# A change to a kernel

A Trainium2 kernel in raw Bass. Each change is traced through the code before it is run; then its result is given, and at the end why.

## The inputs

From the reference program:

~~~python
D_MODEL = 2048
BATCH = 1
SEQ = 256
DEPTH = 1
DEC_BATCH = 8
DEC_SEQ = 8
PAST_LEN = 2048
PAGE_SIZE = 128
D_MIX = 2 * D_MODEL
D_SSM = D_MIX // 2
D_CONV = D_MIX - D_SSM
SSD_HEAD_DIM = 64
SSD_HEADS = D_SSM // SSD_HEAD_DIM
SSD_GROUPS = 4
SSD_REP = SSD_HEADS // SSD_GROUPS
SSD_STATE = 128
SSD_CONV_W = 4
SSD_CHUNK = 128
D_XBC = D_SSM + 2 * SSD_GROUPS * SSD_STATE
CONF_CONV_W = 31
D_FF = 4 * D_MODEL
Z_END = D_SSM
XBC_END = Z_END + D_XBC
DT_END = XBC_END + SSD_HEADS
N_IN = DT_END + 2 * D_CONV
EPS = 1e-6
kernel_name = "hymba_ssd_conformer_sandwich_decoder_step"
_drawn_inputs = setup_inputs
def setup_inputs(seed: int = 0) -> dict:
    key = jax.random.key(seed)
    ks = jax.random.split(key, 24)
    nrm = lambda k, s, sc: jax.random.normal(k, s, jnp.float32) * sc
    dt0 = jnp.exp(jax.random.uniform(ks[8], (DEPTH, SSD_HEADS), jnp.float32) * (math.log(0.1) - math.log(0.001)) + math.log(0.001))
    dt_bias = dt0 + jnp.log(-jnp.expm1(-dt0))
    a_log = jnp.log(jax.random.uniform(ks[9], (DEPTH, SSD_HEADS), jnp.float32, 1.0, 16.0))
    return {
        "x_prompt": nrm(ks[0], (BATCH, SEQ, D_MODEL), 1.0),
        "x_sample": nrm(ks[1], (DEC_BATCH, DEC_SEQ, D_MODEL), 1.0),
        "state_ssm": nrm(ks[2], (DEPTH, DEC_BATCH, SSD_HEADS, SSD_HEAD_DIM, SSD_STATE), 0.3),
        "state_ssd_conv": nrm(ks[3], (DEPTH, DEC_BATCH, SSD_CONV_W - 1, D_XBC), 1.0),
        "state_conformer_conv": nrm(ks[4], (DEPTH, DEC_BATCH, CONF_CONV_W - 1, D_CONV), 0.5),
        "w_in": nrm(ks[5], (DEPTH, D_MODEL, N_IN), D_MODEL ** -0.5),
        "ssd_conv_w": nrm(ks[6], (DEPTH, SSD_CONV_W, D_XBC), SSD_CONV_W ** -0.5),
        "ssd_conv_b": nrm(ks[7], (DEPTH, D_XBC), 0.02),
        "dt_bias": dt_bias,
        "a_log": a_log,
        "d_skip": 1.0 + nrm(ks[10], (DEPTH, SSD_HEADS), 0.1),
        "ssd_norm_w": 1.0 + nrm(ks[11], (DEPTH, D_SSM), 0.05),
        "conf_conv_w": nrm(ks[12], (DEPTH, CONF_CONV_W, D_CONV), CONF_CONV_W ** -0.5),
        "conf_conv_b": nrm(ks[13], (DEPTH, D_CONV), 0.02),
        "conf_norm_w": 1.0 + nrm(ks[14], (DEPTH, D_CONV), 0.05),
        "conf_norm_b": nrm(ks[15], (DEPTH, D_CONV), 0.02),
        "w_out": nrm(ks[16], (DEPTH, D_MIX, D_MODEL), D_MIX ** -0.5),
        "norm_pre_mix": 1.0 + nrm(ks[17], (DEPTH, D_MODEL), 0.05),
        "norm_post_mix": 1.0 + nrm(ks[18], (DEPTH, D_MODEL), 0.05),
        "norm_pre_mlp": 1.0 + nrm(ks[19], (DEPTH, D_MODEL), 0.05),
        "norm_post_mlp": 1.0 + nrm(ks[20], (DEPTH, D_MODEL), 0.05),
        "w_up": nrm(ks[21], (DEPTH, D_MODEL, D_FF), D_MODEL ** -0.5),
        "w_down": nrm(ks[22], (DEPTH, D_FF, D_MODEL), D_FF ** -0.5),
    }
def setup_inputs(seed=0):
    import zlib
    import numpy as np
    out = dict(_drawn_inputs(seed))
    spreads = {}
    factors = {'conf_conv_b': 3.335, 'conf_norm_b': 6.93}
    for name, (base, spread) in spreads.items():
        noise = np.random.default_rng([zlib.crc32(name.encode()), seed]).standard_normal(out[name].shape)
        drawn = base * np.exp(spread * noise) if base else spread * noise
        out[name] = __import__('jax').numpy.asarray(drawn.astype(out[name].dtype))
    for name, factor in factors.items():
        out[name] = (out[name] * factor).astype(out[name].dtype)
    return out
~~~

## The kernel

This version passes the check below. Parts that the changes do not touch are left out, as marked.

~~~python
from contextlib import ExitStack
import numpy as np
import concourse.bass as bass
from concourse import mybir
F32 = mybir.dt.float32
F32R = mybir.dt.float32r
BF16 = mybir.dt.bfloat16
ALU = mybir.AluOpType
ACT = mybir.ActivationFunctionType
ds = bass.ds
P = 128
D = 2048
NT = D // P
SEQ = 256
NB, DS = 8, 8
TOK = SEQ + NB * DS
HEADS, HD, GROUPS, STATE = 32, 64, 4, 128
D_XBC = D + 2 * GROUPS * STATE
NX = D_XBC // P
# ... lines 20 to 24 left out
PEXT = HALO + SEQ
SEXT = HALO + DS
VLEN = PEXT + NB * SEXT
XPEXT = XHALO + SEQ
XSEXT = XHALO + DS
XLEN = XPEXT + NB * XSEXT
VNEW = HALO + NB * DS
XNEW = XHALO + NB * XHALO
# ... lines 33 to 44 left out
class Steps:
    def __init__(self, sem):
        self.sem, self.at, self.made = sem, 0, 0
    def inc(self, ins):
        ins.then_inc(self.sem, 1)
        self.at = self.at + 1
        self.made += 1
        return self.at
# ... lines 53 to 59 left out
def build(nc, x_prompt, x_sample, state_ssm, state_ssd_conv, state_conf, w_in, ssd_conv_w, ssd_conv_b,
# ... lines 61 to 63 left out
    with ExitStack() as ctx:
# ... lines 65 to 87 left out
        xb = place("xb", [P, NX, TOK], at=ar + NT * VLEN)
# ... lines 89 to 92 left out
        sst = place("sst", [NB * XHALO, D_XBC], at=ar + 15360)
# ... lines 94 to 101 left out
        bm = place("bm", [P, NB, P], at=sc + 1024)
        xd = place("xd", [P, 3, P], at=sc + 2048)
        xdd = place("xdd", [P, 3, P], at=sc + 2432)
        h0t = place("h0t", [P, NB, P], at=sc + 2816)
        pst = place("pst", [P, P], at=sc + 3840)
        s0s = place("s0s", [P, P], at=sc + 3968)
# ... lines 108 to 127 left out
        blk = place("blk", [P, NB])
# ... lines 129 to 135 left out
        xs = place("xs", [P, NX, NB * XHALO])
# ... lines 137 to 155 left out
        h0 = place("h0", [P, 2, NB, P], at=sm + 640)
        hout = place("hout", [P, NB, P], at=sm + 2688)
        ecb = place("ecb", [P, 192], at=sm + 3712)
        hts = place("hts", [P, P], at=sm + 3904)
        ysum = place("ysum", [P, TOK], at=sm + 4032)
        gss = place("gss", [P, GROUPS, TOK], at=sm + 4352)
# ... lines 162 to 175 left out
        ps = ctx.enter_context(nc.psum_tensor("ps", [P, 8, 512], F32))
# ... lines 177 to 183 left out
        dve_step, pool_step = sem("dve_step"), sem("pool_step")
# ... lines 185 to 215 left out
        h0_trans, h0t_ready, pstart_done, hts_ready = (
            sem("h0_trans"), sem("h0t_ready"), sem("pstart_done"), sem("hts_ready"))
        selt_ready, cb_masked, span_done = sem("selt_ready"), sem("cb_masked"), sem("span_done")
        ecb_mm, ecb_ready, st_done, hnew_done, pst_done, y_done, y_read, g_done = (
            sem("ecb_mm"), sem("ecb_ready"), sem("st_done"), sem("hnew_done"), sem("pst_done"),
# ... lines 221 to 243 left out
        def v_sample(t, n, lo, hi):
            return vx[:, ds(t, n), PEXT:VLEN].rearrange("p n (b j) -> p n b j", b=NB)[:, :, :, lo:hi]
        def v_sample1(t, lo, hi):
            return vx[:, t, PEXT:VLEN].rearrange("p (b j) -> p b j", b=NB)[:, :, lo:hi]
        def seqs(ap):
            return ap.rearrange("p (b j) -> p b j", b=NB)
# ... lines 250 to 257 left out
        def _(sp):
            sp.dma_start(xn[0:NB * DS, 2, :], x_sample.rearrange("b s d -> (b s) d")).then_inc(x_in[2], 16)
# ... lines 260 to 337 left out
        def _(pool):
# ... lines 339 to 349 left out
            v = st.inc(pool.memset(blk[:], 1.0))
# ... lines 351 to 358 left out
            third = seqs(mtri[:, SEQ:TOK])
            v = st.inc(pool.affine_select(out=third, in_=third, compare_op=ALU.is_ge, fill=0.0, base=64,
                                          pattern=[[DS, NB], [1, DS]], channel_multiplier=-1))
            pool.wait_ge(pool_step, v)
            pool.affine_select(out=third, in_=third, compare_op=ALU.is_ge, fill=0.0, base=-64,
                               pattern=[[-DS, NB], [0, DS]], channel_multiplier=1)
            for part in range(3):
                v = st.inc(pool.affine_select(out=sel[:], in_=sel[:], compare_op=ALU.not_equal, fill=1.0,
# ... lines 367 to 369 left out
            v = st.inc(pool.affine_select(out=blk[:], in_=blk[:], compare_op=ALU.is_ge, fill=0.0, base=-64,
                                          pattern=[[-DS, NB]], channel_multiplier=1))
            pool.wait_ge(pool_step, v)
            pool.affine_select(out=blk[:], in_=blk[:], compare_op=ALU.is_ge, fill=0.0, base=64 + DS - 1,
                               pattern=[[DS, NB]], channel_multiplier=-1).then_inc(consts, 1)
# ... lines 375 to 387 left out
            def gather_v(i):
# ... lines 389 to 392 left out
                pool.tensor_copy(vst[:, :, 0:HALO], v_prompt(2 * i, 2, SEQ, PEXT))
# ... lines 394 to 396 left out
            def store_v(i):
                pool.wait_ge(vtok_ready, i + 1)
                pool.dma_start(p_cc[0, 0, :, ds(256 * i, 256)], vtok[0:HALO, :]).then_inc(vout, 16)
                pool.dma_start(s_cc[0, :, HALO - DS:HALO, ds(256 * i, 256)], vtok[HALO:VNEW, :]
                               ).then_inc(vout, 16)
            def sum_tile(j):
# ... lines 403 to 405 left out
                pool.tensor_tensor(msum[:, 0:SEQ], msum[:, 0:SEQ], vx[:, j, 0:SEQ], ALU.add)
                st.inc(pool.tensor_tensor(seqs(msum[:, SEQ:TOK]), seqs(msum[:, SEQ:TOK]),
                                          v_sample1(j, 0, DS), ALU.add))
# ... lines 409 to 434 left out
            pool.dma_start(s_cc[0, :, 0:HALO - DS, :], state_conf[0, :, DS:HALO, :]).then_inc(old_rows, 16)
# ... lines 436 to 490 left out
            def square_tile(i, j):
# ... lines 492 to 494 left out
                if j == 0:
                    st.inc(pool.tensor_tensor(gss[:, i, :], g, g, ALU.mult))
                    return
                v = st.inc(pool.tensor_tensor(sqp[:], g, g, ALU.mult))
                pool.wait_ge(pool_step, v)
                plain()
                st.inc(pool.tensor_tensor(gss[:, i, :], gss[:, i, :], sqp[:], ALU.add))
# ... lines 502 to 515 left out
            v = st.inc(pool.memset(acc2[:], 0.0))
            pool.wait_ge(pool_step, v)
            def square_pair(t0):
                plain()
                v = st.inc(pool.tensor_tensor(sq2[:], mix[:, ds(t0, 2), :], mix[:, ds(t0, 2), :], ALU.mult))
                pool.wait_ge(pool_step, v)
                plain()
                v = st.inc(pool.tensor_tensor(acc2[:], acc2[:], sq2[:], ALU.add))
# ... lines 524 to 529 left out
            pool.tensor_tensor(acc2[:, 0, :], acc2[:, 0, :], acc2[:, 1, :], ALU.add).then_inc(acc_done, 1)
            pool.wait_ge(rms_mm, 2)
            v = st.inc(pool.memset(acc2[:], 0.0))
            pool.wait_ge(pool_step, v)
            for r in range(7):
                pool.wait_ge(read_dve, 32 + r + 1)
                v = st.inc(pool.tensor_tensor(sq2[:], ya[:, 2 * r:2 * r + 2, :], ya[:, 2 * r:2 * r + 2, :],
                                              ALU.mult))
                pool.wait_ge(pool_step, v)
                v = st.inc(pool.tensor_tensor(acc2[:], acc2[:], sq2[:], ALU.add))
                pool.wait_ge(pool_step, v)
            pool.tensor_tensor(acc2[:, 0, :], acc2[:, 0, :], acc2[:, 1, :], ALU.add).then_inc(acc_done, 1)
# ... lines 542 to 545 left out
        def _(act):
# ... lines 547 to 550 left out
            def split(pair, kq, width=256):
# ... lines 552 to 554 left out
                act.activation(whi[:, kq, :, 0:width], raw[:, kq, :, 0:width], ACT.Copy).then_inc(hi_done, 1)
# ... lines 556 to 560 left out
            for r, c in enumerate((2, 0, 1)):
                n = P if c < 2 else NB * DS
# ... lines 563 to 570 left out
                if r == 0:
                    act.wait_ge(pmx_trans, 1)
                    act.activation(pmx[:], ps[:, 4, 480:480 + NT], ACT.Copy).then_inc(pmx_done, 1)
# ... lines 574 to 578 left out
            def first_halves(h):
                if h == 0:
                    act.wait_ge(raw_ready[0], 16)
                act.activation(whi[:, 0, 2 * h:2 * h + 2, :], raw[:, 0, 2 * h:2 * h + 2, :], ACT.Copy
                               ).then_inc(first_hi if h == 0 else hi_done, 1)
            def x_hi(t):
                act.activation(ahi[:, t, :], ps[:, 4 + t % 4, 0:TOK], ACT.Copy, scale=pmx[:, t:t + 1]
                               ).then_inc(ahi_done, 1)
            def x_keep(t):
                act.activation(xt0[:, t, :], ps[:, 4 + t % 4, 0:TOK], ACT.Copy).then_inc(x_copied, 1)
# ... lines 589 to 608 left out
            def conv_states(batch):
                act.wait_ge(xt_stored, 16)
                act.wait_ge(dt_mm, 1)
                for t in range(2 * batch, 2 * batch + 2):
                    act.wait_ge(cst_trans, t + 1)
                    act.activation(v_sample1(t, 0, HALO), ps[:, 7 - 3 * (t % 2), 0:NB * HALO].rearrange(
                        "p (b j) -> p b j", b=NB), ACT.Copy).then_inc(cst_done, 1)
            def xconv_states(h):
                act.wait_ge(sst_trans, h + 1)
                act.activation(xs[:, 12 * h:12 * h + 12, :], ps[:, 5, 0:288].rearrange("p (t r) -> p t r", t=12),
                               ACT.Copy).then_inc(sst_done, 1)
            def dt_part(c):
# ... lines 621 to 633 left out
                if c == 7:
                    act.wait_ge(dt_trans, 1)
                    act.activation(tcol[:], ps[:, 4, 0:288].rearrange("p (c r) -> p c r", c=3), ACT.Copy
# ... lines 637 to 642 left out
            def v_rows(i):
# ... lines 644 to 646 left out
                act.activation(vtok[:], ps[0:VNEW, 5, 0:256], ACT.Copy).then_inc(vtok_ready, 1)
            def conv_begin(j):
# ... lines 649 to 651 left out
                act.activation(vacc()[:, 0:SEQ], vx[:, j, k:k + SEQ], ACT.Identity, scale=w, bias=b)
                act.activation(seqs(vacc()[:, SEQ:TOK]), v_sample1(j, k, k + DS), ACT.Identity, scale=w,
# ... lines 654 to 679 left out
            act.activation(par[:, :, R_CONV:R_CONV + TAPS].rearrange("p t r -> p r t"),
                           ps[:, 5, 0:TAPS * NT].rearrange("p (r t) -> p r t", t=NT), ACT.Copy)
            act.activation(par[:, :, R_VEC:NROW].rearrange("p t r -> p r t"),
                           ps[:, 6, 0:P].rearrange("p (r t) -> p r t", t=NT), ACT.Copy)
            act.activation(sw[:].rearrange("p t r -> p r t"),
                           ps[:, 6, P:P + (XTAPS + 1) * NX].rearrange("p (r t) -> p r t", t=NX), ACT.Copy
                           ).then_inc(par_done, 1)
            act.wait_ge(dt_mm, 1)
            act.activation(dsum[:], ps[:, 4, 0:TOK], ACT.Copy).then_inc(dt_copied, 1)
# ... lines 689 to 692 left out
            def xbc_evac(i, p):
# ... lines 694 to 698 left out
                buf = xe[:, p, :, XPEXT:XLEN].rearrange("p n (b j) -> p n b j", b=NB)
                act.activation(buf[:, :, :, 0:XHALO],
                               xs[:, ds(4 * i + 2 * p, 2), :].rearrange("p n (b j) -> p n b j", b=NB), ACT.Copy)
                act.activation(xe[:, p, :, XHALO:XPEXT], ps[:, 2 * p:2 * p + 2, 0:SEQ], ACT.Copy)
                act.activation(buf[:, :, :, XHALO:XSEXT],
                               ps[:, 2 * p:2 * p + 2, SEQ:TOK].rearrange("p n (b j) -> p n b j", b=NB),
                               ACT.Copy).then_inc(read_act, 1)
# ... lines 706 to 711 left out
            def xbc_silu(i, p):
                act.wait_ge(xconv_done, 2 * i + p + 1)
                for n in range(2):
                    t = 4 * i + 2 * p + n
                    act.activation(xb[:, t, 0:SEQ], xacc(n)[:, 0:SEQ], ACT.Silu)
                    last = act.activation(seqs(xb[:, t, SEQ:TOK]), seqs(xacc(n)[:, XPEXT:XLEN])[:, :, 0:DS],
                                          ACT.Silu)
                last.then_inc(xb_done, 1)
            def x_rows(i):
# ... lines 721 to 723 left out
                act.activation(xtok[:], ps[0:XNEW, 5, :], ACT.Copy).then_inc(xtok_ready, 1)
# ... lines 725 to 762 left out
            def square_group(gg):
                act.wait_ge(cent_done, gg + 1)
                if gg == 3:
                    act.wait_ge(sq_added, 1)
                buf = sqb[gg if gg < 3 else 1]
                act.activation(buf[:, :, 0:SEQ], v_prompt(4 * gg, 4, 0, SEQ), ACT.Square)
                for n in range(4):
                    last = act.activation(seqs(buf[:, n, SEQ:TOK]), v_sample1(4 * gg + n, 0, DS), ACT.Square)
                last.then_inc(sq_ready, 1)
            z(0)
            with act.Fori(1, 3) as i:
                z(i)
            def conf_silu(gg):
                act.wait_ge(cn_done, gg + 1)
                for t in range(4 * gg, 4 * gg + 4):
                    w, b = par[:, t, R_NW:R_NW + 1], par[:, t, R_NB:R_NB + 1]
                    tile = cf[:, t, :]
                    last = act.activation(tile, tile, ACT.Silu, bias=b, scale=w)
                last.then_inc(silu_done, 1)
            act.wait_ge(vout, 2 * 16 * 8)
            act.wait_ge(xout, 2 * 16 * 6)
            for c in range(8):
                ahead(Q_Z, 3, c)
                if c == 2:
                    square_group(0)
                    square_group(1)
                if c == 3:
                    square_group(2)
                    square_group(3)
                    expect_root()
                if c == 5:
                    act.wait_ge(sq_used, 1)
                    root(rb[:], ps[:, 5, 0:TOK])
                if c == 6:
                    z_silu(3, 0)
            conf_silu(0)
            conf_silu(1)
            z_silu(3, 1)
            conf_silu(2)
            def load_h0(T, slot):
                act.dma_start(h0[:, slot], state_ssm[0].rearrange("b (t e) p n -> (e p) t b n", e=2)[:, T]
                              ).then_inc(h0_in[slot], 16)
            def store_h(T):
                act.wait_ge(hnew_done, T + 1)
                act.dma_start(s_ssm[0].rearrange("b (t e) p n -> (e p) t b n", e=2)[:, T], hout[:]
                              ).then_inc(hout_out, 16)
# ... lines 809 to 821 stand in the diff
                act.wait_ge(gn_mm, g + 1)
                act.activation(gss[:, g, :], ps[:, 5, 0:TOK], ACT.Copy).then_inc(gn_kept, 1)
            def gate_root(g):
                act.wait_ge(gn_kept, g + 1)
                act.activation(gss[:, g, :], gss[:, g, :], ACT.Sqrt, bias=eps[:, 0:1], scale=float(GROUPS)
                               ).then_inc(rooted, 1)
            def gate_hi(g):
                act.wait_ge(gn_done, g + 1)
                for t in range(4 * g, 4 * g + 4):
                    act.activation(ghi[:, t, :], zg[:, t, :], ACT.Copy, scale=par[:, t, R_SSD:R_SSD + 1]
                                   ).then_inc(ghi_done, 1)
            def wc(i, final=False):
                for j in range(4):
                    T = 4 * i + j
                    first = isinstance(i, int) and i == 0 and j == 0
                    ahead(Q_WC, i, 2 * j)
                    if j == 0:
                        act.wait_ge(bt_trans, i + 1)
                        act.activation(btok[:], ps[:, 4, 0:384].rearrange("p (c n) -> p c n", c=3), ACT.Copy
                                       ).then_inc(btok_ready, 1)
                    if first:
# ... lines 843 to 849 stand in the diff
                                   ).then_inc(h0t_ready, 1)
                    if not first:
                        act.wait_ge(hnew_done, T)
                    if not (final and j == 3):
                        load_h0(T + 1, (j + 1) % 2)
                    if j == 0 and i >= 2:
                        gate_hi(i - 2)
# ... lines 857 to 869 stand in the diff
                        act.activation(mix[:, ds(4 * i + 2 * p, 2), :], gemm_bank(0), ACT.Copy
                                       ).then_inc(read_act, 1)
                    if j == 1 and i >= 1:
                        gate_root(i - 1)
                    store_h(T)
            act.wait_ge(dt_ready, 1)
            act.wait_ge(xb_done, 12)
            act.wait_ge(msum_done, 1)
            load_h0(0, 0)
            act.wait_ge(cn_done, 4)
            for i in range(3):
                wc(i)
            wc(3, final=True)
            ahead(Q_WS, 0, 0)
            gate_hi(2)
            for c in range(1, 4):
                ahead(Q_WS, 0, c)
            gate_keep(3)
            gate_root(3)
            ahead(Q_WS, 0, 4)
            gate_hi(3)
            for c in range(5, 8):
                ahead(Q_WS, 0, c)
            with act.Fori(1, 4) as i:
                for c in range(8):
                    ahead(Q_WS, i, c)
            expect_root()
            ahead(Q_MLP, 0, 0)
            for n in range(2):
                act.wait_ge(mix_last, n + 1)
                act.activation(sqm[:, n, :], mix[:, NT - 2 + n, :], ACT.Square).then_inc(sqm_done, 1)
            act.wait_ge(rms_mm, 1)
            root(q1[:], ps[:, 4, 0:TOK])
            ahead(Q_MLP, 0, 1)
            def square_x1(g):
                act.activation(sqx[:, 4 * g:4 * g + 4, :], mix[:, 4 * g:4 * g + 4, :], ACT.Square
                               ).then_inc(sqx_done, 1)
            for t in range(NT):
                act.wait_ge(xp_done, t + 1)
                act.activation(ahi[:, t, :], mix[:, t, :], ACT.Copy, scale=par[:, t, R_PREMLP:R_PREMLP + 1]
                               ).then_inc(ahi_done, 1)
                if t % 4 == 3:
# ... lines 912 to 916 left out
            def hidden(q, i, p):
# ... lines 918 to 921 left out
                act.activation(hhi[:, ds(4 * i + 2 * p, 2), :], hs[:], ACT.Copy).then_inc(hhi_done, 1)
# ... lines 923 to 927 left out
            def scaled(t):
                act.activation(yw[t // 12][:, t % 12, :], ya[:, t, :], ACT.Copy,
                               scale=par[:, t, R_POSTMLP:R_POSTMLP + 1]).then_inc(yw_done, 1)
            def keep_rows(g):
                act.wait_ge(x1_trans, g + 1)
                act.activation(yo[:, 0:2, 512 * g:512 * g + 512], ps[:, 4:6, :], ACT.Copy)
                rows, col = slice(64 * (g % 2), 64 * (g % 2) + 64), 1024 * (g // 2)
                act.activation(yo[rows, 2, col:col + 512], ps[0:64, 6, :], ACT.Copy).then_inc(x1_rows, 1)
# ... lines 936 to 948 left out
            def down(q, i, last=False):
                for c in range(8):
                    if not (last and c >= 6):
                        ahead(q_down(q), i, c)
                    if c % 4 == 3 and isinstance(q, int) and q == 0:
                        p = c // 4
                        act.wait_ge(weights_used, 4 * (q_down(q) + 2 * i + p) + 4)
                        act.activation(ya[:, ds(4 * i + 2 * p, 2), :], gemm_bank(p), ACT.Copy
# ... lines 957 to 988 left out
            for k, (g, c) in enumerate(OUT_BLOCKS):
                if c == 1:
                    act.wait_ge(out_done, k + 1)
                    act.dma_start(y_prompt[0, P:SEQ, 512 * g:512 * g + 512], yo[:, 1, 512 * g:512 * g + 512]
# ... lines 993 to 1001 left out
        def _(dve):
            st = Steps(dve_step)
# ... lines 1004 to 1012 left out
            dve.memset(xn[NB * DS:P, 2, :], 0.0).then_inc(xs_done, 1)
# ... lines 1014 to 1017 left out
            for r, c in enumerate((2, 0, 1)):
                n = P if c < 2 else NB * DS
# ... lines 1020 to 1059 left out
            dve.tensor_tensor(dfold[:], ident[:, 0:2 * HEADS], ident[:, 2 * HEADS:P], ALU.add).then_inc(fold_step, 1)
            dve.wait_ge(fold_step, 1)
            dve.tensor_tensor(dfold[:, 0:HEADS], dfold[:, 0:HEADS], dfold[:, HEADS:2 * HEADS], ALU.add
                              ).then_inc(fold_done, 1)
            def chain(ins):
                dve.wait_ge(dve_step, st.inc(ins))
# ... lines 1066 to 1068 left out
            def dt_part(c):
                if c == 0:
# ... lines 1071 to 1078 left out
                    chain(dve.memset(seqs(hw[:, CUM, SEQ:TOK])[:, :, 0:1], 0.0))
                if c == 1:
                    dve.wait_ge(dt_act, 2)
                    chain(dve.tensor_scalar(row(A), row(E), 2.0, None, ALU.add))
# ... lines 1083 to 1086 left out
                if c == 2:
                    for n in (15, 13, 11, 9, 7, 5, 3):
                        chain(dve.scalar_tensor_tensor(out=row(A), in0=row(A), scalar=1.0 / n, in1=row(S2),
                                                       op0=ALU.add, op1=ALU.mult))
                if c == 3:
                    chain(dve.scalar_tensor_tensor(out=row(A), in0=row(A), scalar=1.0, in1=row(E),
                                                   op0=ALU.add, op1=ALU.mult))
                    chain(dve.scalar_tensor_tensor(out=row(X), in0=row(A), scalar=2.0, in1=row(DTE),
                                                   op0=ALU.mult, op1=ALU.add))
                    chain(dve.tensor_scalar(row(A), row(X), dcol[:, 1:2], -1.0, ALU.mult, ALU.mult))
                    chain(dve.tensor_tensor_scan(out=row(E), data0=row(CUM), data1=row(A), initial=0.0,
                                                 op0=ALU.mult, op1=ALU.add))
# ... lines 1099 to 1103 left out
                    dve.tensor_tensor(seqs(hw[:, DL, SEQ:TOK]),
                                      seqs(hw[:, E, SEQ:TOK])[:, :, DS - 1:DS].to_broadcast([HEADS, NB, DS]),
                                      seqs(hw[:, E, SEQ:TOK]), ALU.subtract).then_inc(dt_dve, 1)
# ... lines 1107 to 1125 left out
            def make_v(i):
                dve.wait_ge(weights_used, 8 if isinstance(i, int) and i == 0 else 4 * (Q_GLU + 2 * i + 1) + 4)
                dve.wait_ge(read_act, i + 1)
                dve.tensor_tensor(v_prompt(2 * i, 2, HALO, PEXT), ps[:, 2:4, 0:SEQ], sg[:, :, 0:SEQ], ALU.mult)
                for n in range(2):
                    last = dve.tensor_tensor(v_sample1(2 * i + n, HALO, SEXT), seqs(ps[:, 2 + n, SEQ:TOK]),
                                             seqs(sg[:, n, SEQ:TOK]), ALU.mult)
# ... lines 1133 to 1136 left out
            def conv(j, c):
# ... lines 1138 to 1141 left out
                acc = (vacc()[:, 0:SEQ], seqs(vacc()[:, SEQ:TOK]))
                for k in range(CUTS[c] - 1, CUTS[c + 1] - 1, -1):
                    src = (vx[:, j, k:k + SEQ], v_sample1(j, k, k + DS))
                    for s in range(2):
                        if k < TAPS - 2:
                            dve.wait_ge(dve_step, part_at[s])
                        ins = dve.scalar_tensor_tensor(
                            out=acc[s] if k else src[s], in0=src[s], scalar=par[:, j, R_CONV + k:R_CONV + k + 1],
                            in1=acc[s], op0=ALU.mult, op1=ALU.add)
                        if k == 0 and s == 1:
                            ins.then_inc(conv_turn, 1)
                        else:
                            part_at[s] = st.inc(ins)
# ... lines 1155 to 1175 left out
            def xconv(i, p):
                dve.wait_ge(xacc_begun, 2 * i + p + 1)
                last_at = [0] * 2
                for k in range(XTAPS - 2, -1, -1):
                    for n in range(2):
                        t = 4 * i + 2 * p + n
                        acc = xacc(n)[:, 0:XLEN - XHALO]
                        if k < XTAPS - 2:
                            dve.wait_ge(dve_step, last_at[n])
                        ins = dve.scalar_tensor_tensor(out=acc, in0=xe[:, p, n, k:k + XLEN - XHALO],
                                                       scalar=sw[:, t, k:k + 1], in1=acc, op0=ALU.mult,
                                                       op1=ALU.add)
                        if k == 0 and n == 1:
                            ins.then_inc(xconv_done, 1)
                        else:
                            last_at[n] = st.inc(ins)
# ... lines 1192 to 1217 left out
            row_p = row[:, 0:SEQ].unsqueeze(1).to_broadcast([P, 4, SEQ])
            row_s = seqs(row[:, SEQ:TOK]).unsqueeze(1).to_broadcast([P, 4, NB, DS])
            def center(gg):
                v = v_prompt(4 * gg, 4, 0, SEQ)
                dve.tensor_tensor(v, v, row_p, ALU.subtract)
                v = v_sample(4 * gg, 4, 0, DS)
                dve.tensor_tensor(v, v, row_s, ALU.subtract).then_inc(cent_done, 1)
            def normalize(gg):
                dve.wait_ge(weights_used, 4 * (Q_WC - 1) + gg + 1)
                out = cf[:, 4 * gg:4 * gg + 4, :]
                dve.tensor_tensor(out[:, :, 0:SEQ], v_prompt(4 * gg, 4, 0, SEQ), row_p, ALU.mult)
                dve.tensor_tensor(out[:, :, SEQ:TOK].rearrange("p n (b j) -> p n b j", b=NB),
                                  v_sample(4 * gg, 4, 0, DS), row_s, ALU.mult).then_inc(cn_done, 1)
# ... lines 1231 to 1243 left out
            for n in range(3):
# ... lines 1245 to 1247 left out
                dve.tensor_tensor(sqb[0][:], sqb[0][:], sqb[n + 1 if n < 2 else 1][:], ALU.add
                                  ).then_inc(sq_added, 1)
            dve.wait_ge(sq_added, 3)
            dve.tensor_tensor(sqb[0][:, 0:2, :], sqb[0][:, 0:2, :], sqb[0][:, 2:4, :], ALU.add).then_inc(sq_added, 1)
# ... lines 1252 to 1277 left out
            def wc(i):
                for j in range(4):
                    T = 4 * i + j
                    first = isinstance(i, int) and i == 0 and j == 0
                    if not first:
                        ahead(Q_WC, i, 2 * j)
                    dve.wait_ge(xtile_trans, T + 1)
                    if not first:
                        dve.wait_ge(y_done, T)
                    dve.tensor_tensor(xd[:].rearrange("p c (h d) -> p c h d", h=2), xt3,
                                      tcol[:, :, ds(HEADS + 2 * T, 2)].unsqueeze(3).to_broadcast([P, 3, 2, HD]),
                                      ALU.mult)
                    dve.tensor_tensor(xdd[:].rearrange("p c (h d) -> p c h d", h=2), xt3,
                                      tcol[:, :, ds(2 * HEADS + 2 * T, 2)].unsqueeze(3).to_broadcast([P, 3, 2, HD]),
                                      ALU.mult).then_inc(xd_ready, 1)
                    cb = ps[:, 2, 0:TOK]
                    if j == 0:
                        dve.wait_ge(cb_done, i + 1)
                        dve.tensor_tensor(cb, cb, mtri[:], ALU.mult).then_inc(cb_masked, 1)
                        dve.wait_ge(cb_masked, i + 1)
                    if first:
                        conf_act(2)
                    dve.wait_ge(exp_done, 2 * T + 1)
                    dve.tensor_tensor(wgt[:, 0, :], cb, wgt[:, 0, :], ALU.mult).then_inc(mixw_done, 1)
                    if j == 0:
                        dve.wait_ge(btok_ready, i + 1)
                        if not first:
                            dve.wait_ge(st_done, 4 * i)
                        dve.tensor_tensor(bm[:], btok[:, 2, :].unsqueeze(1).to_broadcast([P, NB, P]),
                                          blk[:].unsqueeze(2).to_broadcast([P, NB, P]), ALU.mult
                                          ).then_inc(bm_ready, 1)
                    if j == 1 and i >= 2:
                        gate_lo(i - 2)
                    if j == 2 and i >= 1:
                        gate_scale(i - 1)
                    if j == 3 and i >= 1:
                        gate_mult(i - 1)
                    ahead(Q_WC, i, 0 if first else 2 * j + 1)
                    dve.wait_ge(exp_done, 2 * T + 2)
                    dve.tensor_tensor(wgt[:, 1, :], cb, wgt[:, 1, :], ALU.mult).then_inc(mixw_done, 1)
                    if first:
                        conf_act(3)
                        ahead(Q_WC, i, 1)
                    dve.wait_ge(st_done, T + 1)
                    dve.wait_ge(ecb_ready, T + 1)
                    if not first:
                        dve.wait_ge(hout_out, 16 * T)
                        dve.wait_ge(pst_out, 16 * T)
                    v = st.inc(dve.tensor_scalar(s0s[:], ps[:, 4, 0:P], ecb[:, P - 1:P], None, ALU.mult))
                    dve.wait_ge(dve_step, v)
                    dve.tensor_tensor(pst[:], ps[:, 4, P:2 * P], s0s[:], ALU.add).then_inc(pst_done, 1)
                    for b in range(NB):
                        col = P + DS * b + DS - 1
                        last = dve.scalar_tensor_tensor(
                            out=hout[:, b, :], in0=h0[:, j % 2, b, :], scalar=ecb[:, col:col + 1],
                            in1=ps[:, 6 + b // 4, (b % 4) * P:(b % 4 + 1) * P], op0=ALU.mult, op1=ALU.add)
                    last.then_inc(hnew_done, 1)
                    dve.wait_ge(y_done, T + 1)
                    v1 = st.inc(dve.tensor_tensor(yoff[:], ps[:, 5, TOK:512], ecb[:], ALU.mult))
                    v2 = st.inc(dve.scalar_tensor_tensor(
                        out=ysum[:], in0=xb[:, T, :], scalar=par[:, T, R_DSKIP:R_DSKIP + 1],
                        in1=ps[:, 5, 0:TOK], op0=ALU.mult, op1=ALU.add))
                    dve.wait_ge(dve_step, v2)
                    dve.tensor_tensor(ysum[:, P:TOK], ysum[:, P:TOK], yoff[:], ALU.add).then_inc(y_read, 1)
                    dve.wait_ge(y_read, T + 1)
                    dve.tensor_tensor(zg[:, T, :], ysum[:], zg[:, T, :], ALU.mult).then_inc(g_done, 1)
                    dve.wait_ge(g_done, T + 1)
            dve.wait_ge(dt_ready, 1)
            dve.wait_ge(read_act, 28)
            for i in range(4):
                wc(i)
            def first_ws():
                ahead(Q_WS, 0, 0)
                gate_lo(2)
                for c in range(1, 4):
                    ahead(Q_WS, 0, c)
                gate_scale(3)
                gate_mult(3)
                ahead(Q_WS, 0, 4)
                gate_lo(3)
                for c in range(5, 8):
                    ahead(Q_WS, 0, c)
                dve.wait_ge(hout_out, 16 * NT)
                for c in range(3):
                    last = dve.tensor_scalar(diag[:, c, :], ident[:], sx[:, c:c + 1], None, ALU.mult)
                last.then_inc(sdiag_done, 1)
                for p in range(2):
                    dve.wait_ge(weights_used, 4 * Q_WS + 7 + p)
                    m = mix[:, 2 * p:2 * p + 2, :]
                    dve.tensor_tensor(m, gemm_bank(p), m, ALU.add).then_inc(read_dve, 1)
            def scale_x(g):
                x = xr[:, 4 * g:4 * g + 4, :]
                dve.tensor_tensor(x, x, ps[:, 5, 0:TOK].unsqueeze(1).to_broadcast([P, 4, TOK]), ALU.mult
                                  ).then_inc(q1s_done, 1)
            def ws(i, last=False, scale_from=None):
                for c in range(8):
                    ahead(Q_WS, i, c)
                    if scale_from is not None and c in (1, 5):
                        scale_x(scale_from + c // 4)
                    if c % 4 == 3:
                        p = c // 4
                        if not (last and p):
                            dve.wait_ge(weights_used, 4 * (Q_WS + 2 * i + p) + 4)
                        if last and p:
                            for n in range(2):
                                dve.wait_ge(*((mix_tile, 1) if n == 0 else (weights_used, 4 * (Q_WS + 7) + 4)))
                                m = mix[:, NT - 2 + n, :]
                                ins = dve.tensor_tensor(m, ps[:, 2 + n, 0:TOK], m, ALU.add)
                                ins.then_inc(mix_last, 1)
                            dve.sem_inc(read_dve, 1)
                        else:
                            m = mix[:, ds(4 * i + 2 * p, 2), :]
                            dve.tensor_tensor(m, gemm_bank(p), m, ALU.add).then_inc(read_dve, 1)
# ... lines 1391 to 1412 left out
            def x1_sum(t):
                dve.wait_ge(t4_done, t + 1)
                dve.scalar_tensor_tensor(out=mix[:, t, :], in0=mix[:, t, :],
                                         scalar=par[:, t, R_POSTMIX:R_POSTMIX + 1], in1=t4[:, t % 4, :],
                                         op0=ALU.mult, op1=ALU.add).then_inc(xp_done, 1)
# ... lines 1418 to 1430 left out
            for g in range(1, 4):
                dve.wait_ge(sqx_done, g + 1)
                if g > 1:
                    dve.wait_ge(dve_step, v)
                v = st.inc(dve.tensor_tensor(sqx[:, 0:4, :], sqx[:, 0:4, :], sqx[:, 4 * g:4 * g + 4, :], ALU.add))
                if g == 1:
                    ahead(Q_MLP, 0, 6)
            dve.wait_ge(dve_step, v)
# ... lines 1439 to 1441 left out
            v = st.inc(dve.tensor_tensor(qq[:], q1[:], q1[:], ALU.mult))
            dve.wait_ge(dve_step, v)
            dve.wait_ge(rms_mm, 2)
            dve.scalar_tensor_tensor(out=qq[:], in0=qq[:], scalar=EPS, in1=ps[:, 5, 0:TOK], op0=ALU.mult,
                                     op1=ALU.add).then_inc(var2_done, 1)
# ... lines 1447 to 1473 left out
            def down(q, i, last=False):
                for c in range(8):
                    if not (last and c >= 6):
                        ahead(q_down(q), i, c)
                    if c % 4 == 3 and not (isinstance(q, int) and q == 0):
                        p = c // 4
                        if last and p:
                            for n in range(2):
                                dve.wait_ge(tile_used, n + 1)
                                m = ya[:, NT - 2 + n, :]
                                dve.tensor_tensor(m, ps[:, 2 + n, 0:TOK], m, ALU.add).then_inc(last_added, 1)
                                if n == 0:
                                    dve.wait_ge(acc_done, 3)
                                    dve.wait_ge(sqm_done, 3)
                                    dve.tensor_tensor(acc2[:, 0, :], acc2[:, 0, :], sqm[:, 0, :], ALU.add
# ... lines 1489 to 1492 left out
                        dve.tensor_tensor(m, gemm_bank(p), m, ALU.add).then_inc(read_dve, 1)
# ... lines 1494 to 1497 left out
            v = st.inc(dve.reciprocal(q1[:], q1[:]))
            dve.wait_ge(dve_step, v)
# ... lines 1500 to 1516 left out
            for k, (g, c) in enumerate(OUT_BLOCKS):
# ... lines 1518 to 1523 left out
                dve.scalar_tensor_tensor(out=rows_out, in0=ps[:, OUT_BANKS[k % 7], :], scalar=rcol[:, c:c + 1],
                                         in1=rows_out, op0=ALU.mult, op1=ALU.add).then_inc(out_done, 1)
        @block.tensor
        def _(pe):
# ... lines 1528 to 1607 left out
            for k in range(NT):
                own = slice(HEADS * (k % 4), HEADS * (k % 4) + HEADS)
# ... lines 1610 to 1721 left out
            def scan_front(i, j):
                T = 4 * i + j
                first = isinstance(i, int) and i == 0 and j == 0
                if j == 0:
                    if not first:
                        pe.wait_ge(pst_done, T)
                        pe.wait_ge(hts_ready, T)
# ... lines 1729 to 1732 left out
                    for c, off in enumerate((0, P, TOK - P)):
                        last = pe.transpose(ps[:, 4, c * P:(c + 1) * P], xb[:, NT + i, off:off + P], ident[:])
                    last.then_inc(bt_trans, 1)
                    for c, off in enumerate((0, P, TOK - P)):
                        hi = min((c + 1) * P, TOK)
                        last = pe.matmul(ps[:, 2, c * P:hi], xb[:, NT + i, off:off + P], xb[:, NT + GROUPS + i, c * P:hi],
# ... lines 1739 to 1741 left out
                else:
                    pe.wait_ge(pst_done, T)
                for c, off in enumerate((0, P, TOK - P)):
                    last = pe.transpose(ps[:, 4, c * P:(c + 1) * P], xb[:, T, off:off + P], ident[:])
# ... lines 1746 to 1750 left out
                for b in range(NB):
                    last = pe.transpose(ps[:, 6 + b // 4, (b % 4) * P:(b % 4 + 1) * P], h0[:, j % 2, b, :],
                                        ident[:])
                last.then_inc(h0_trans, 1)
                if j == 1 and i:
                    gate_mean(i - 1)
            def gate_mean(g):
                pe.wait_ge(gss_done, g + 1)
                pe.wait_ge(y_read, 4 * g + 5 if g < 3 else NT)
                pe.matmul(ps[:, 5, 0:TOK], mean1[:], gss[:, g, :], start=True, stop=True).then_inc(gn_mm, 1)
            def segment(T, e, first):
                if not (first and e == 0):
                    pe.wait_ge(exp_done, 2 * T + e)
                pe.matmul(ps[:, 3, 0:TOK], sel[:, ds(2 * T + e, 1)].to_broadcast([P, P]), cum3[:],
                          start=True, stop=True).then_inc(seg_done, 1)
            def within():
                for c in range(3):
                    lo, hi = c * P, min((c + 1) * P, TOK)
                    for e in range(2):
                        last = pe.matmul(ps[e * HD:(e + 1) * HD, 5, lo:hi], xd[:, c, e * HD:(e + 1) * HD],
                                         wgt[:, e, lo:hi], start=True, stop=True)
                return last
            def scan_back(i, j):
                T = 4 * i + j
                first = isinstance(i, int) and i == 0 and j == 0
                segment(T, 1, first)
                if not first:
                    pe.wait_ge(ecb_ready, T)
                pe.wait_ge(selt_ready, T + 1)
                pe.wait_ge(mixw_done, 2 * T + 1)
                pe.matmul(ps[:, 2, TOK:512], selt[:].rearrange("p h d -> p (h d)"),
                          ecum3[:, P:TOK], start=True, stop=True).then_inc(ecb_mm, 1)
                pe.wait_ge(xd_ready, T + 1)
                pe.wait_ge(btok_ready, i + 1)
                pe.matmul(ps[:, 4, 384:512], btok[:, 0, :], xdd[:, 0, :], start=True, stop=True
                          ).then_inc(pstart_done, 1)
                if not first:
                    pe.wait_ge(y_read, T)
                if j == 1 and i:
                    pe.wait_ge(gn_kept, i)
                pe.wait_ge(h0t_ready, T + 1)
                pe.wait_ge(bm_ready, i + 1)
                for h in range(2):
# ... lines 1794 to 1804 stand in the diff
                        pe.matmul(ps[quarter, 5, 448 + DS * b:456 + DS * b], h0t[:, b, quarter],
                                  xb[:, NT + GROUPS + i, SEQ + DS * b:SEQ + DS * (b + 1)], start=True, stop=True)
                pe.wait_ge(mixw_done, 2 * T + 2)
                within().then_inc(y_done, 1)
            def wc(i):
                first = isinstance(i, int) and i == 0
                for j in range(4):
                    p, kq = j // 2, 2 * (j % 2)
                    if first and j < 2:
                        pe.wait_ge(act_ready, NT + 4 * kq + 4)
                    if kq == 0:
                        pe.wait_ge(read_act, 28 + 2 * i + p if not first or p else 27)
                    granule(Q_WC + 2 * i + p, kq, 0, ahi, alo)
                    scan_front(i, j)
                    if first and j < 2:
                        pe.wait_ge(act_ready, NT + 4 * kq + 8)
                    granule(Q_WC + 2 * i + p, kq + 1, 0, ahi, alo)
                    scan_back(i, j)
            for i in range(4):
                wc(i)
            def piece(s, slot, kq, bank, hi, lo, first=False):
                pe.wait_ge(lo_done[slot], s // 4 + 1)
                for n in range(2):
                    out = ps[:, bank + n, 0:TOK]
                    for k in range(4):
                        kk = 4 * kq + k
                        if first and n == 0:
                            pe.wait_ge(act_ready, 2 * NT + kk + 1)
                        wh, wl = whi[:, slot, k, n * P:(n + 1) * P], wlo[:, slot, k, n * P:(n + 1) * P]
                        pe.matmul(out, wh, hi[:, kk, :], start=(kk == 0), stop=False)
                        pe.matmul(out, wh, lo[:, kk, :], start=False, stop=False)
                        last = pe.matmul(out, wl, hi[:, kk, :], start=False, stop=(kk == NT - 1))
                last.then_inc(weights_used, 1)
            def gemm(pair0, i, hi, lo, counts, operand=None):
                for p in range(2):
                    for s, v in counts(p):
                        pe.wait_ge(s, v)
                    for kq in range(4):
                        if operand and p == 0:
                            pe.wait_ge(operand[0], operand[1] + operand[2] * (kq + 1))
                        granule(pair0 + 2 * i + p, kq, 2 * p, hi, lo)
            for s in range(8):
                p, kq = WS_FIRST[s]
                if s == 0:
                    pe.wait_ge(read_act, 36)
                if s == 2:
                    pe.wait_ge(mixw_done, 2 * NT)
                    pe.wait_ge(ecb_ready, NT)
# ... lines 1853 to 1915 left out
            def quarter(q, last_read):
# ... lines 1917 to 1923 left out
            def turn_x1(g):
# ... lines 1925 to 1927 left out
                for n in range(4):
                    t, cols = 4 * g + n, slice(n * P, (n + 1) * P)
                    pe.transpose(ps[:, 4, cols], mix[:, t, 0:P], ident[:])
                    pe.transpose(ps[:, 5, cols], mix[:, t, P:SEQ], ident[:])
                    last = pe.transpose(ps[0:64, 6, cols], mix[:, t, SEQ:TOK], ident[:])
                last.then_inc(x1_trans, 1)
            quarter(1, lambda p: [(read_act, 43 + p)])
            quarter(2, lambda p: [(read_dve, 15 + p)])
            quarter(3, lambda p: [(read_dve, 23 + p)])
# ... lines 1937 to 1955 left out
            def mean_rows(squares, first, stop):
# ... lines 1957 to 1959 left out
                for h in range(2):
                    last = pe.matmul(ps[64 * h:64 * h + 64, COL_BANKS[2], 0:1], squares[:, SEQ:TOK], mean1[:, 0:1],
                                     start=first, stop=stop)
                return last
            def turn_out(k):
# ... lines 1965 to 1967 left out
                for h in range(2 if c == 2 else 1):
                    for n in range(4):
                        t = 4 * (g + h) + n
                        rows, lo = (slice(0, P), c * P) if c < 2 else (slice(64 * h, 64 * h + 64), SEQ)
# ... lines 1972 to 1997 left out
_OUTS = [(1, SEQ, D), (NB, DS, D), (1, 1, HEADS, HD, STATE), (1, 1, XHALO, D_XBC), (1, 1, HALO, D),
         (1, NB, HEADS, HD, STATE), (1, NB, XHALO, D_XBC), (1, NB, HALO, D)]
# ... lines 2000 to 2014 left out
~~~

## The check

Each version is built for the chip and then run in the instruction-level simulator with its race detector on. The run must end, and the outputs must be finite and agree with the reference within bounds. A version can fail by a data race, a semaphore race, a deadlock, NaN or inf, wrong values, a read of memory that it has not written, or a refusal by the build. The simulator fills memory that was never written with NaN and refuses most reads of bytes that still belong to an earlier tile.

## Change 1, to the kernel above

~~~diff
--- before.py
+++ after.py
@@ -809,13 +809,14 @@
                 act.wait_ge(pst_done, T + 1)
                 act.dma_start(p_ssm[0, 0].rearrange("(t e) p n -> (e p) t n", e=2)[:, T], pst[:]
                               ).then_inc(pst_out, 16)
-            def decay(T, e):
+            def distances(T, e):
                 act.wait_ge(seg_done, 2 * T + e + 1)
                 for c in range(3):
                     lo, hi = c * P, min((c + 1) * P, TOK)
                     last = act.activation(wgt[:, e, lo:hi], ps[:, 3, lo:hi], ACT.Relu, scale=-1.0,
                                           bias=tcol[:, c, ds(2 * T + e, 1)])
                 last.then_inc(span_done, 1)
+            def decays(T, e):
                 act.wait_ge(span_done, 2 * T + e + 1)
                 act.activation(wgt[:, e, :], wgt[:, e, :], ACT.Exp, scale=-1.0).then_inc(exp_done, 1)
             def gate_keep(g):
@@ -843,7 +844,8 @@
                         conf_silu(3)
                     else:
                         act.wait_ge(y_done, T)
-                    decay(T, 0)
+                    distances(T, 0)
+                    decays(T, 0)
                     act.wait_ge(h0_trans, T + 1)
                     act.activation(h0t[:, 0:4, :], ps[:, 6, :].rearrange("p (b n) -> p b n", b=4), ACT.Copy)
                     act.activation(h0t[:, 4:8, :], ps[:, 7, :].rearrange("p (b n) -> p b n", b=4), ACT.Copy
@@ -857,13 +859,14 @@
                     if j == 1 and i >= 1:
                         gate_keep(i - 1)
                     ahead(Q_WC, i, 2 * j + 1)
+                    distances(T, 1)
+                    act.wait_ge(pstart_done, T + 1)
+                    act.activation(hts[:], ps[:, 4, 384:512], ACT.Copy).then_inc(hts_ready, 1)
+                    decays(T, 1)
                     act.wait_ge(ecb_mm, T + 1)
                     if not first:
                         act.wait_ge(y_read, T)
                     act.activation(ecb[:], ps[:, 2, TOK:512], ACT.Copy).then_inc(ecb_ready, 1)
-                    act.wait_ge(pstart_done, T + 1)
-                    act.activation(hts[:], ps[:, 4, 384:512], ACT.Copy).then_inc(hts_ready, 1)
-                    decay(T, 1)
                     if j % 2:
                         p = j // 2
                         act.wait_ge(weights_used, 4 * (Q_WC + 2 * i + p) + 4)
@@ -1794,11 +1797,11 @@
                     own_rows = slice(64 + 32 * h, 96 + 32 * h)
                     pe.matmul(ps[:, 6 + h, :], xdd[own_rows, 2, :], bm[own_rows, 4 * h:4 * h + 4, :],
                               start=True, stop=True)
-                pe.wait_ge(hts_ready, T + 1)
-                pe.matmul(ps[:, 5, TOK:448], hts[:], xb[:, NT + GROUPS + i, P:SEQ], start=True, stop=True)
                 for c in range(2):
                     last = pe.matmul(ps[:, 4, c * P:(c + 1) * P], xdd[:, c, :], btok[:, c, :], start=True, stop=True)
                 last.then_inc(st_done, 1)
+                pe.wait_ge(hts_ready, T + 1)
+                pe.matmul(ps[:, 5, TOK:448], hts[:], xb[:, NT + GROUPS + i, P:SEQ], start=True, stop=True)
                 for b in range(NB):
                     for e in range(4):
                         quarter = slice(e * P // 4, (e + 1) * P // 4)
~~~

### Trace

1. The hunks, in order.
   - ACT helpers: `decay` is split. `distances` is three Relus from bank 3 into `wgt[:, e]` with `span_done`; `decays` waits `span_done`, runs Exp and increments `exp_done`.
   - ACT e=0 call: both helpers back to back.
   - ACT second half: the order was ecb copy (bank 2), hts copy (bank 4), distances, Exp. It is now distances(T,1), hts copy, Exp(T,1), ecb copy.
   - PE `scan_back`: the two `ps[:, 4, c*P:(c+1)*P]` matmuls and `st_done` move above `pe.wait_ge(hts_ready, T + 1)` and the bank 5 `hts` matmul.

2. Is the split itself sound? For T=0, `distances(0,0)` waits `seg_done` 1 and makes `span_done` 1; `decays(0,0)` waits 1. For e=1 the values are 2 and 2. For T=15 they are 31, then 32. The `span_done` wait still precedes the Exp that rereads `wgt`, so this matches the old sequence.

3. Can the new ACT order deadlock? At T=0, `distances(0,1)` needs `seg_done` 2. PE `segment(0,1)` waits only `exp_done` 1, made by `decays(0,0)`. `pstart_done` 1 then needs `selt_ready` 1, `mixw_done` 1 (DVE after `exp_done` 1), `xd_ready` 1 and `btok_ready` 1, none of which needs `exp_done` 2 or `ecb_ready` 1 in the printed lines. At T=7, PE also needs `ecb_ready` 7, made in the previous trip. `y_read` T needs `y_done` T, already waited for at the trip's top. No printed cycle appears; the `selt_ready` producer is left out.

4. Is `wgt[:, 1]` overwritten too early by the earlier Relu? Its last readers are DVE and the previous `within()`, ending in `y_done` T. ACT has `act.wait_ge(y_done, T)` before the e=0 helpers. The same wait protects `hts`, since its matmul precedes `within()` on PE, whose matmuls complete in order.

5. Which accesses did the old PE wait order? `pstart` writes `ps[:, 4, 384:512]`; ACT reads it with `act.activation(hts[:], ps[:, 4, 384:512], ...)`. Formerly PE waited `hts_ready` T+1 before writing columns 0:256 of bank 4. The bytes are disjoint, but the Trainium skill's PSUM page says that two engines in one bank and quadrant collide even at disjoint columns, and asks for a guard per bank.

6. Does another wait replace it? After `pstart_done`, PE passes `y_read` T, possibly `gn_kept` i, `h0t_ready` T+1 and `bm_ready` i+1. `h0t_ready` is incremented earlier in ACT's trip, before the hts copy. The others come from the DVE of the previous trip, from `gate_keep`, or from the DVE's `bm`. At T=0, after the two bank 6/7 matmuls, PE writes bank 4 columns 0:128 and 128:256 with nothing saying that `hts_ready` has reached 1. At T=5 the wait would be for 6, and again it comes after those writes. The bank 6/7 matmuls give time, not an order. This is an unordered ACT read against a PE write in bank 4, all 128 partitions.

7. What did the old ACT order close in bank 2? DVE reads `cb = ps[:, 2, 0:TOK]` for `wgt[:, 1]` after `exp_done` 2T+2. The ecb copy reads `ps[:, 2, TOK:512]`. Formerly that copy came before Exp(T,1) and before the increment DVE waits for. Now it follows Exp(T,1). At T=0, `exp_done` 2 releases DVE while ACT goes on to the ecb copy. DVE's `ecb_ready` wait stands after its `wgt[:, 1]` multiply, too late. The two bank 2 reads are therefore unordered, and the same page counts colliding reads as an error too.

8. Are DVE's bank 4 reads ordered after the hts copy? DVE waits `st_done` T+1 and `ecb_ready` T+1, and ecb now follows hts on ACT. The `ecb_ready` increment closes that pair. `pst_done` then holds the next transposes when j is not 0; for j = 0 both `pst_done` and `hts_ready` are waited for.

9. Does the early start=True in bank 4 destroy the pstart sum? It clears bits, not data, and columns 384:512 are not overwritten. `hts` keeps its values if no collision disturbs the read; no separate arithmetic fault follows.

10. Weighing: no deadlock, semaphore ambiguity or illegal operand is found. Two bank guards are lost, from T=0 on: bank 4 between PE writes and the hts read, and bank 2 between two readers. The PE write against the ACT read is the stronger race, and it is missing on every trip. The forecast is a PSUM bank conflict reported as a data race. The remaining doubt is whether the detector asks for ordering at bank granularity when columns are disjoint.

Verdict before the run: it fails with a data race (chance of passing: 14 in 100).

### Result

The version failed with a data race.

~~~text
PsumBankConflict: PSUM bank conflict (core 0): PE WRITE(ps) and the earlier Activation READ(ps) both use PSUM bank 4, partitions 0-31, and nothing orders them: the earlier instruction is Activation instruction #440 and engine PE is only synchronized with Activation instructions through #434.
Prior Instruction I-2440 : ACT Activation wait:S[pstart_done]>=1 out=[dt.float32@hts_126_set:[[128, 128], [1, 128]]] in=[dt.float32@ps_set+2432:[[4096, 128], [1, 128]], 0, 1, 0] func=ActivationFunctionType.Copy  update:S[hts_ready]++1
Current Instruction I-10332 :  PE Matmult out=[dt.float32@ps_set+2048:[[4096, 128], [1, 128]]] in=[dt.float32@btok_68_set:[[384, 128], [1, 128]], dt.float32@xdd_71_set:[[384, 128], [1, 128]]] start_tensor_calc=True stop_tensor_calc=True tile_size=(128, 128) tile_position=(0, 0) 
~~~

## Trying a fix

Step 6 found this: I-2440 is ACT's hts copy at T=0, I-10332 PE's first bank 4 write. PE needs hts_ready T+1 before those writes. Step 7's bank 2 pair stays open, so the ecb copy must precede Exp(T,1) again.

~~~diff
--- before.py
+++ after.py
@@ -863,9 +863,9 @@
                     act.wait_ge(pstart_done, T + 1)
                     act.activation(hts[:], ps[:, 4, 384:512], ACT.Copy).then_inc(hts_ready, 1)
-                    decays(T, 1)
                     act.wait_ge(ecb_mm, T + 1)
                     if not first:
                         act.wait_ge(y_read, T)
                     act.activation(ecb[:], ps[:, 2, TOK:512], ACT.Copy).then_inc(ecb_ready, 1)
+                    decays(T, 1)
                     if j % 2:
                         p = j // 2
@@ -1798,8 +1798,8 @@
                     pe.matmul(ps[:, 6 + h, :], xdd[own_rows, 2, :], bm[own_rows, 4 * h:4 * h + 4, :],
                               start=True, stop=True)
+                pe.wait_ge(hts_ready, T + 1)
                 for c in range(2):
                     last = pe.matmul(ps[:, 4, c * P:(c + 1) * P], xdd[:, c, :], btok[:, c, :], start=True, stop=True)
                 last.then_inc(st_done, 1)
-                pe.wait_ge(hts_ready, T + 1)
                 pe.matmul(ps[:, 5, TOK:448], hts[:], xb[:, NT + GROUPS + i, P:SEQ], start=True, stop=True)
                 for b in range(NB):
~~~

PE now waits for the hts copy before its bank 4 writes, and exp_done 2T+2 again tells DVE that the ecb copy has left bank 2. Both waits ACT meets before Exp(T,1), pstart_done and ecb_mm, need only exp_done 2T+1 in the printed lines, so no cycle appears. The split, the earlier hts copy and the later hts matmul remain. The left-out selt_ready producer is the main doubt. Chance of passing: 93 in 100.

The patched version passed the check.

The patched version passes: the patch cures the bank 4 fault. No run tested the bank 2 hunk alone, and none was on a chip. The two bank 4 matmuls no longer precede the `hts_ready` wait, though they still precede the `hts` matmul, and the Exp ahead of the `ecb` copy is given up. "Must precede" is too strong: a DVE wait for `ecb_ready` T+1 ahead of its second multiply would order the bank 2 pair too, but no run tried it. "PE's first bank 4 write" is false: transposes and `pstart` precede it. "Both waits" omits `seg_done` 2T+2, `span_done` 2T+2 and `y_read` T. "Need only exp_done 2T+1" is false: both also need `selt_ready` T+1 and, after the first trip, `ecb_ready` T, and `pstart_done` needs `xd_ready` T+1 and `btok_ready` i+1 as well.

## Why change 1 failed

The PSUM skill page's rule decides by bank and quadrant, not by bytes. Before the change, the `hts_ready` wait stood ahead of the matmuls, and the `ecb` copy ahead of Exp(T,1).

A chip can be harmed: the page reports `PSUM_COLLISION` and wrong read data when a TensorE write overlaps a ScalarE read there. No run shows whether the two overlap in time on a chip.

The trace in hindsight. The forecast was right, and steps 5 and 6 decided it. The result settles the doubt in step 10: the detector requires order within a bank although the columns are disjoint. Step 7's bank 2 pair was not reported by the failing run; by the printed lines it is a real lost guard, and the patched version closes it. The failing run stopped at T=0, so it does not settle step 3's absence of deadlock for change 1; the patched version ran to the end, with another order.

To carry over. When a PSUM access is moved ahead of a semaphore wait, or a semaphore increment ahead of a PSUM access, check every other engine's access to the same bank and quadrant that the old order guarded, including accesses at disjoint columns, and not only the operand the wait seems to serve.
